# A change to a kernel

A Trainium2 kernel in Tile. Each change is traced through the code before it is run; then its result is given, and at the end why.

## The inputs

From the reference program:

~~~python
D_MODEL = 1024
BATCH = 1
SEQ = 128
DEPTH = 1
DEC_BATCH = 1
DEC_SEQ = 512
PAST_LEN = 256
GRID_W = 64
CHUNK = 128
N_RET_HEADS = 4
RET_DK = D_MODEL // 8
RET_DV = D_MODEL // 4
RET_QK = N_RET_HEADS * RET_DK
RET_V = N_RET_HEADS * RET_DV
N_SG_GROUPS = 4
SG_WIDTH = D_MODEL
SG_GROUP = SG_WIDTH // N_SG_GROUPS
D_FF = ((8 * D_MODEL // 3 + 127) // 128) * 128
N_MOD = 9
ROPE_THETA = 10000.0
EPS = 1e-6
IN_SIZES = (RET_QK, RET_QK, RET_V, RET_V, SG_WIDTH, SG_WIDTH, 2 * D_MODEL)
IN_WIDTH = sum(IN_SIZES)
IN_SPLITS = tuple(int(s) for s in np.cumsum(IN_SIZES)[:-1])
kernel_name = "hybrid_retention_gmlp_diffusion_step"
_first_inputs = setup_inputs
_narrow_inputs = setup_inputs
~~~

The reference program's inputs, by name, type and shape:

~~~text
x_prompt: float32 [1, 128, 1024]
x_sample: float32 [1, 512, 1024]
state_ret_fwd: float32 [1, 1, 4, 128, 256]
state_ret_bwd: float32 [1, 1, 4, 128, 256]
c: float32 [1, 1024]
c_ctx: float32 [1024]
w_ada: float32 [1, 1024, 9216]
b_ada: float32 [1, 9216]
g_norm: float32 [1, 6, 1024]
w_ffn1_in: float32 [1, 1024, 5632]
w_ffn1_out: float32 [1, 2816, 1024]
w_in: float32 [1, 1024, 7168]
ret_decay_logit: float32 [1, 2, 4]
g_ret: float32 [1, 1024]
w_ret_br: float32 [1, 1024, 1024]
g_sg: float32 [1, 1024]
b_sg: float32 [1, 1024]
w_sp: float32 [1, 4, 128, 128]
b_sp: float32 [1, 4, 128]
w_sg_br: float32 [1, 1024, 1024]
w_out: float32 [1, 1024, 1024]
w_ffn2_in: float32 [1, 1024, 5632]
w_ffn2_out: float32 [1, 2816, 1024]
~~~

## The kernel

This version passes the check below. Parts that the changes do not touch are left out, as marked.

~~~python
from collections import deque
from contextlib import ExitStack
import numpy as np
import concourse.bass as bass
import concourse.tile as tile
from concourse import mybir
from concourse._compat import with_exitstack
F32 = mybir.dt.float32
F32R = mybir.dt.float32r
I32 = mybir.dt.int32
BF16 = mybir.dt.bfloat16
AF = mybir.ActivationFunctionType
ALU = mybir.AluOpType
PSUM = bass.MemoryType.PSUM
# ... lines 15 to 25 stand in the diff
NAHEAD = 5
RING = 5
RAW = 3
PEP = (0, 1, 2, 4, 7)
COLS = {"A": (0, NA), "B": (NA, T)}
GROUPS = {"A": ((0, NA, 0),), "B": ((NA, LAT, 0), (LAT, T, 1))}
@with_exitstack
def hybrid_kernel(ctx, tc, xT, wada, smalls, win1, wout1, wgrp, wmix, win2, wout2,
                  s0f, s0b, gsg, bsg, wsp, bsp, rope, consts,
                  yT, nsf, nsb):
    nc = tc.nc
    ctx.enter_context(tc.manual_schedule())
    const = ctx.enter_context(tc.tile_pool(name="const", bufs=1))
    ring = ctx.enter_context(tc.tile_pool(name="ring", bufs=1))
    stat = ctx.enter_context(tc.tile_pool(name="stat", bufs=1))
    nrm = ctx.enter_context(tc.tile_pool(name="nrm", bufs=1))
    pm = ctx.enter_context(tc.tile_pool(name="pm", bufs=5, space=PSUM))
    px = ctx.enter_context(tc.tile_pool(name="px", bufs=3, space=PSUM))
    dram = ctx.enter_context(tc.tile_pool(name="dram", bufs=1, space=bass.MemoryType.DRAM))
# ... lines 45 to 98 stand in the diff
            else:
                hi, lo = (t[:, :w // P, where * P:(where + 1) * P] for t in (HH, HL))
            A.copy(hi, raw)
            (eng or (V if i % 2 else G)).tensor_tensor(lo, raw, r32(hi), op=ALU.subtract)
            wts[i] = (hi, lo)
            state["prep"] += 1
    def take(ahead=2, eng=None):
# ... lines 106 to 111 stand in the diff
    ones = const.tile([P, P], F32, name="ones")
    V.memset(ones, 1.0)
    mods = const.tile([P, 2, 72], F32, name="mods")
    small = const.tile([P, 152], F32, name="small")
    gn = small[:, 0:48].rearrange("p (i k) -> p i k", i=6)
    bada_s, gret_s, lgm = small[:, 48:120], small[:, 120:128], small[:, 128:136]
    cT = small[:, 136:152].rearrange("p (g k) -> p g k", g=2)
    sv = const.tile([P, 2, 6, KT], F32, name="sv")
    Dm = const.tile([P, NH, P], F32, name="Dm")
    Gfb = const.tile([P, NH, 2, P], F32, name="Gfb")
# ... lines 122 to 128 stand in the diff
    xscr = dram.tile([P, KT, T], F32, name="xscr")
    def newton_rsqrt(pool, dst, src, scale, tag):
        n = dst.shape[-1]
        v = pool.tile([P, 8], F32, tag="nv", name=f"nv{tag}", bufs=2)[:, :n]
        y = pool.tile([P, 8], F32, tag="ny", name=f"ny{tag}", bufs=2)[:, :n]
        t = pool.tile([P, 8], F32, tag="nt", name=f"nt{tag}", bufs=2)[:, :n]
        V.tensor_scalar(v, src, scale, EPS, op0=ALU.mult, op1=ALU.add)
        V.tensor_scalar(y.bitcast(I32), v.bitcast(I32), -0.5, float(0x5F3759DF), op0=ALU.mult, op1=ALU.add)
        V.tensor_scalar(v, v, -0.5, None, op0=ALU.mult)
        for it in range(3):
# ... lines 139 to 141 left out
            for b in range(n):
                c = slice(b, b + 1)
                V.scalar_tensor_tensor((dst if it == 2 else y)[:, c], t[:, c], 1.5, y[:, c], op0=ALU.add, op1=ALU.mult)
    def mm3(ps, w, h, ks, c0, c1, kk0=0, start=None, stop=None):
        whi, wlo = w
        hh, hl = h
        for n, k in enumerate(ks):
            wc = kk0 + n
            first = (n == 0) if start is None else (start and n == 0)
            last = (n == len(ks) - 1) if stop is None else (stop and n == len(ks) - 1)
            PE.matmul(ps, lhsT=whi[:, wc, :], rhs=hh[:, k, c0:c1], start=first, stop=False)
            PE.matmul(ps, lhsT=whi[:, wc, :], rhs=hl[:, k, c0:c1], start=False, stop=False)
            PE.matmul(ps, lhsT=wlo[:, wc, :], rhs=hh[:, k, c0:c1], start=False, stop=last)
    def tok_mm(ps, w, k, c):
        whi, wlo = w
        tk = slice(c * P, (c + 1) * P)
        PE.matmul(ps, lhsT=HH[:, k, tk], rhs=whi[:, k % 2, :], start=k == 0, stop=False)
        PE.matmul(ps, lhsT=HL[:, k, tk], rhs=whi[:, k % 2, :], start=False, stop=False)
        PE.matmul(ps, lhsT=HH[:, k, tk], rhs=wlo[:, k % 2, :], start=False, stop=k == KT - 1)
    class Norm:
# ... lines 162 to 168 left out
        def square(self, src, sq=None):
# ... lines 170 to 176 left out
        def add(self, sq, eng):
            if eng is PE:
                self.terms.append(sq)
            else:
                eng.tensor_tensor(self.acc, self.acc, sq, op=ALU.add)
        def colsum(self, cs=None):
            nb = self.n // P
            if cs is None:
                cs = px.tile([P, 512], F32, tag="px", name=f"cs{self.tag}")
# ... lines 186 to 190 left out
        def rsqrt(self):
            nb = self.n // P
# ... lines 193 to 197 left out
    def ntmp(pool, n, name):
        return pool.tile([P, NA], F32, tag="ntmp", name=name, bufs=5)[:, :n]
    def h_pre(pool, part, R, X, k, si, mi, tag, act=False):
        c0, c1 = COLS[part]
# ... lines 202 to 213 left out
        c0, c1 = COLS[part]
        eng.tensor_tensor(HL[:, k, c0:c1], hf, r32(HH[:, k, c0:c1]), op=ALU.subtract)
    def x_tile(pool, part, R, X, Y, k, si, tag):
        c0, c1 = COLS[part]
# ... lines 218 to 224 left out
    def ada_load(upto):
        while adas["dma"] < min(upto, 72):
            d = adas["dma"]
            if d < 16 and d % NWA >= WA:
                wa = (st_tiles + F1_tiles)[d % NWA - WA]
            else:
                wa = pa.tile([P, 1024], F32, tag="wa", name=f"wa{d}", bufs=WA)
# ... lines 232 to 236 left out
        V.tensor_tensor_reduce(out=jk, in0=adas[t], in1=cb[:, 0, :], scale=1.0, scalar=0.0,
                               op0=ALU.mult, op1=ALU.add, accum_out=mods[:, 0, ADA[t]:ADA[t] + 1])
    def ada_ctx(t):
        jk = pa.tile([P, 1024], BF16, tag="junk", name=f"junkc{t}", bufs=1)
        V.tensor_tensor_reduce(out=jk, in0=adas[t], in1=cb[:, 1, :], scale=1.0, scalar=0.0,
                               op0=ALU.mult, op1=ALU.add, accum_out=mods[:, 1, ADA[t]:ADA[t] + 1])
    def ada_step(n):
        for _ in range(n):
# ... lines 245 to 259 left out
    def mod_done(c):
        V.tensor_tensor(mods[:, :, c * 8:c * 8 + 8], mods[:, :, c * 8:c * 8 + 8],
                        bada_s[:, c * 8:c * 8 + 8].unsqueeze(1).to_broadcast([P, 2, 8]), op=ALU.add)
        if c in NORM_OF:
            i = NORM_OF[c]
            gb = gn[:, i, :].unsqueeze(1).to_broadcast([P, 2, KT])
            src = mods[:, :, c * 8:c * 8 + 8]
# ... lines 267 to 270 left out
    class Boundary:
        def __init__(self, X, Y, SRC, kt, accumulate, si, sn, mn, tag, spill=None, out=None, pre=()):
# ... lines 273 to 280 left out
        def run(self, script):
            for op in script.split():
                c, _, arg = op.partition(":")
                if c in "VG":
                    stream(state["prep"] + 1, ENG[c])
                elif c[0] in self.lead:
                    self.lead[c[0]](*([int(c[1:])] if c[1:] else []), *([int(x) for x in arg]))
                elif c[0] == "d":
                    self.pre[int(c[1])]()
                else:
                    p, k, e = c[1], c[2:3], c[3:]
                    getattr(self, "op_" + c[0])(p, *([int(k)] if k else []), *([ENG[e]] if e else []))
        def op_w(self, p, m, last=False):
# ... lines 294 to 302 left out
        def op_e(self, p, m):
            c0, c1 = COLS[p]
            y, ps = self.Y[:, m, c0:c1], self.t.pop(("m" + p, m))
            if self.accumulate:
                V.tensor_tensor(y, y, ps, op=ALU.add)
            else:
                A.copy(y, ps)
        def op_q(self, p, m):
            c0, c1 = COLS[p]
            self.t["q" + p, m] = self.n1[p].square(self.Y[:, m, c0:c1])
        def op_u(self, p, m, eng):
            self.n1[p].add(self.t.pop(("q" + p, m)), eng)
# ... lines 315 to 318 left out
        def op_s(self, p):
            self.n1[p].spread()
            if self.sn is not None:
                self.n2[p] = Norm(nrm, p, f"{self.tag}x{p}")
        def op_x(self, p, k):
            self.t["x" + p, k] = x_tile(nrm, p, self.n1[p].R, self.X, self.Y, k, self.si, self.tag)
        def op_p(self, p, k):
            c0, c1 = COLS[p]
            self.n2[p].square(self.X[:, k, c0:c1], self.t["x" + p, k])
        def op_y(self, p, k, eng):
            self.n2[p].add(self.t.pop(("x" + p, k)), eng)
        def op_o(self, p, k=None, single=False):
            c0, c1 = COLS[p]
            if k is None:
                SP.dma_start(self.spill[:, :, c0:c1], self.X[:, :, c0:c1])
# ... lines 334 to 339 stand in the diff
            self.n2[p].rsqrt()
        def op_S(self, p):
            self.n2[p].spread()
        def op_h(self, p, k, eng):
            self.t["h" + p, k] = h_pre(nrm, p, self.n2[p].R, self.X, k, self.sn, self.mn, self.tag, eng is A)
        def op_l(self, p, k, eng):
            h_post(p, self.t.pop(("h" + p, k)), k, eng)
        def op_z(self, p, k):
            for g0, g1, g in GROUPS[p]:
                y = self.Y[:, k, g0:g1]
                A.activation(y, y, AF.Copy, scale=sv[:, g, self.si, k:k + 1])
        def op_r(self, p):
            c0, c1 = COLS[p]
            r = self.t["r" + p] = self.n1[p].acc
            A.copy(r, self.n1[p].R[:, :c1 - c0])
        def op_g(self, p, k, eng):
            c0, c1 = COLS[p]
            y = self.Y[:, k, c0:c1]
            eng.tensor_tensor(y, y, self.n1[p].R[:, :c1 - c0] if eng is V else self.t["r" + p], op=ALU.mult)
        def op_f(self, p, k, eng):
            x = self.X[:, k, slice(*COLS[p])]
            eng.tensor_tensor(x, x, self.Y[:, k, slice(*COLS[p])], op=ALU.add)
    ENG = {"V": V, "G": G, "A": A, "P": PE, "s": True}
    H = (HH, HL)
# ... lines 364 to 370 stand in the diff
            A.activation(s, pa_, AF.Silu)
            V.tensor_tensor(s, s, pb_, op=ALU.mult)
            A.copy(hh[:, j, c0:c1], s)
            V.tensor_tensor(hl[:, j, c0:c1], s, r32(hh[:, j, c0:c1]), op=ALU.subtract)
        def blockB(f, j, w, later=False, free=False):
            psB = (px if free else pm).tile([P, 512], F32, tag="px" if free else "pm", name=f"pB{tag}{f}")
            def one():
                mm3(psB[:, 0:nb], w[0], H, range(KT), NA, T)
            def two():
                mm3(psB[:, nb:2 * nb], w[1], H, range(KT), NA, T)
                evac(f, j, "B", psB[:, :nb], psB[:, nb:2 * nb])
            if later:
                return [one, two]
# ... lines 384 to 390 stand in the diff
                pool, HID = opener()
                hh, hl = HID
                finish(lambda i: evac(i, i, "A", pss[2 * i][:, :NA], pss[2 * i + 1][:, :NA]))
                for i in range(2):
                    blockB(f + i, i, ws[2 * i:2 * i + 2], free=i == 0)
                    stream(state["use"] + 2 * i + 1)
                lead = list(zip(ws[4:], pss[4:]))
                f += 2
            while f < f1:
                pair = []
                for ab in "ab":
                    if lead:
                        pair.append(lead.pop(0))
                    else:
                        w, ps = take(), psum(f"p{ab}{tag}{f}")
                        mm3(ps[:, :NA], w, H, range(KT), 0, NA)
                        pair.append((w, ps))
                (wa, psa), (wb, psb) = pair
                evac(f, f - f0, "A", psa[:, :NA], psb[:, :NA])
                if defer and f == NF - 1:
                    state["hfree"] = True
                    deferred = blockB(f, f - f0, (wa, wb), True)
                else:
# ... lines 414 to 420 stand in the diff
                        c0, c1 = COLS[part]
                        ps = psum(f"po{tag}{p}{m}{part}")
                        mm3(ps[:, :c1 - c0], w, HID, range(f1 - f0), c0, c1)
                        if p == 0:
                            A.copy(Y[:, m, c0:c1], ps[:, :c1 - c0])
                        else:
# ... lines 427 to 432 stand in the diff
        d2 i dw2 d4 c0 c1 c2 q0 dw5 q1 q2 q3 c3 q4 q5 q6 d12 s1 T0:4 T1:48 d10 q7 A dx s0 T2 R G V T3:32 m0 h0
        m1 d3 s3 g0 H1 k0:0 V k0:1 dw1 g1 G k1:0 s2 T4:48 k0:2 V L6 L7 k1:1 m3 k1:2 h3 T5:8 k0:3 m2 k0:4 M7
        T8:48 H2 T9:24 l2 M6 k1:3 m4 h4 N1 g3 d16 L10 L11 N0 l4 m5 H5 k1:4 L12 M10 k2 N2 S6 L13 k3 k4 m6 M11
        T14:16 M12 S10 S7 S11 h6 M13 Y S13 T15:48 m7 Z h7 g5 b0 n5 b1 b2 S12 g6 n3 B0 b3 B1 g7 b4 B4 a5 B2 n6 C3
        k5 b6 k6 b7 C6 k7 C7 B5"""
    START2 = ""
    B1A = """
        V wA0 G mA0 G V eA0 wA2 qA0 V mA3 mA5 wA6 mA6 wA1 mA1 mA2 mA4 eA3 eA5 G eA6 qA5 uA5V eA2 eA1 qA3 qA2 qA1
        qA6 uA2V eA4 uA6G mA7 eA7 qA4 uA4G uA3G uA1G qA7 d0 uA7V cA nA G d1 sA xA2 xA3 xA0 xA5 G wB1 pA0 pA3 mB0
        yA3G mB1 mB4 eB1 xA1 pA5 pA1 pA2 xA4 eB0 xA6 xA7 pA6 qB0 pA4 yA5G yA2G yA1G eB4 yA6G pA7 yA7P wB3 wB5
        yA4P mB3 mB5 mB2 eB3 eB5 eB2 G qB4 qB3 qB2 qB1 qB5 uB3V uB5G uB2G uB4G CA NA mB6 eB6 V G qB6 uB6V SA
        hA0A mB7 uB1V eB7 lA0G qB7 uB7P hA1V lA1G hA2A lA2G cB nB k0:1 k0:2 k1:1 k1:2 sB k0:0 k2:2 k2:1 k1:0
        hA4A hA3A xB0"""
    B1B = """
# ... lines 447 to 450 left out
        k6:4 k7:4 oA oB V V E3 E4"""
    B2A = """
        V G V wA0 mA0 mA1 mA2 wA3 G eA1 mA3 wA4 eA0 G eA3 qA0 qA3 qA1 mA5 mA6 mA4 eA2 G eA6 eA5 eA4 qA4 qA2 mA7
        qA6 qA5 eA7 uA1V uA2V uA5V wB0 qA7 uA6V uA4V uA3V uA7V cA mB0 nA wB1 sA mB1 eB0 G xA0 xA2 G xA1 xA7 xA4
        xA3 wB5 pA0 eB1 pA2 pA1 yA1G yA2G mB5 mB3 xA6 xA5 pA4 qB0 eB5 mB2 pA7 eB3 pA3 qB1 eB2 pA6 qB2 pA5 yA4G
        uB1G mB4 yA6P yA3V yA7V yA5V V G G qB3 CA uB2V NA uB3V mB6 SA eB6 eB4 qB4 hA0V qB5 hA1V lA0V uB4G mB7
        uB5G lA1G qB6 G eB7 hA2V qB7 hA4A k0:0 uB6V lA2V uB7V k0:1 k0:2 k0:3 k1:3 k0:4 cB hA3A k1:2 k1:0 k1:4
        hA5A nB sB k2:2 lA5V xB2 xB0 xB4 lA3G lA4G xB3 pB0 k3:2 k2:3 k2:0 pB4 pB2 hA6A xB1 pB3 pB1 yB4G k3:3
        k1:1 k2:4 k4:2 k0:5 k2:1 yB1P k3:1 k3:4 yB2G yB3G lA6G xB6 xB7 xB5 k5:2 k3:0 k4:0 k4:4 k4:3 k1:5 k5:3
        pB7 pB6 pB5 yB6V yB5V hA7V yB7G lA7G k6:2 k2:5 CB k6:3 k5:4 k4:1 NB k7:2 SB k5:0 k7:3 k6:4 k5:1 k3:5
        k4:5 k6:1 k6:0 k7:1 k7:0 k5:5 k6:5 k7:5 k7:4"""
# ... lines 462 to 468 stand in the diff
        eB7 uB6V qB7 uB7P cB zB7 zB6 zB2 nB sB rB gB4G gB0V gB1V fB0V oB0s fB4G oB4s gB3V gB2V fB1G oB1s fB2V
        oB2s gB7V fB3G oB3s gB5V fB7G gB6V fB5V oB5s oB7s fB6V oB6s"""
    def decays(pool, dst):
        e = pool.tile([P, 8], F32, name="lg_e")
# ... lines 473 to 477 left out
        V.tensor_tensor(e, e, lgm, op=ALU.min)
        A.activation(e, e, AF.Exp)
        yield
        V.tensor_scalar(z, e, 2.0, None, op0=ALU.add)
        V.reciprocal(z, z)
        V.tensor_tensor(z, z, e, op=ALU.mult)
        V.tensor_tensor(z2, z, z, op=ALU.mult)
        V.memset(acc, 1.0 / 19)
        for n in (17, 15, 13, 11, 9, 7, 5, 3, 1):
            V.tensor_tensor(acc, acc, z2, op=ALU.mult)
            V.tensor_scalar(acc, acc, 1.0 / n, None, op0=ALU.add)
            if n in (15, 9):
                yield
        V.tensor_tensor(acc, acc, z, op=ALU.mult)
        V.tensor_scalar(lg, lgm, 0.0, None, op0=ALU.min)
        V.scalar_tensor_tensor(lg, acc, -2.0, lg, op0=ALU.mult, op1=ALU.add)
# ... lines 494 to 498 left out
        A.activation(gC, lg, AF.Exp, scale=float(P))
# ... lines 500 to 511 left out
        V.tensor_scalar(Gfb, Gfb, QS, None, op0=ALU.mult)
    with ExitStack() as es:
# ... lines 514 to 518 left out
        dst = pa.tile([P, 4, P], F32, name="dst")
# ... lines 520 to 527 left out
        pes = [px.tile([P, 512], F32, tag="px", name=f"adaps{i}") for i in range(2)]
        hfs, ws1, ps1, cps = {}, [], [], []
# ... lines 530 to 584 left out
        def o_k(k, us="01234"):
            for i in map(int, us):
                if len(ps1) == i:
                    ps1.append(psum(f"pAf1_{i}"))
                mm3(ps1[i][:, :NA], ws1[i], H, [k], 0, NA, kk0=k, start=k == 0, stop=k == KT - 1)
        OPS = {
            "c": o_c, "s": o_s, "q": o_q, "d": lambda *xs: [o_d(x) for x in xs], "T": o_T, "m": o_m, "S": o_S, "h": o_h, "H": lambda k: o_h(k, False), "b": o_b, "a": lambda k: o_b(k, True), "N": o_N, "k": o_k,
            "i": lambda: A.activation(cT, cT, AF.Silu),
            "V": lambda: ws1.append(take(0, V)),
            "G": lambda: ws1.append(take(0, G)),
            "L": ada_lat,
            "M": lambda t: G.tensor_tensor(adas[t], adas[t], cb[:, 1, :], op=ALU.mult),
            "X": ada_ctx,
            "l": lambda k: h_post("A", hfs[k], k, V),
            "g": lambda k: h_post("A", hfs[k], k, G),
            "B": lambda k: h_post("B", hfs[KT + k], k, G),
            "C": lambda k: h_post("B", hfs[KT + k], k, V),
            "n": lambda k: mod_first(k, 1),
            "A": lambda: (nxA.colsum(), nxA.rsqrt()), "R": nxA.spread,
            "Y": lambda: (nxB.colsum(pes[1][:, 256:512]), nxB.rsqrt()), "Z": nxB.spread,
        }
        def run(script):
            for op in script.split():
                arg = op[1:].split(":")
                OPS[op[0]](*([] if not arg[0] else [arg[0] if op[0] == "d" else int(arg[0])]), *arg[1:])
        def finish(evac):
            evac(0)
            evac(1)
# ... lines 613 to 619 stand in the diff
            cnt["n"] += 1
            if cnt["n"] == 1:
                cnt["dec"] = decays(pa, dst)
            next(cnt["dec"], None)
            if kind == 0:
                ada_step(2)
            elif cnt["n"] % 4:
                ada_step(1)
        def open_hidden():
# ... lines 629 to 635 stand in the diff
        state["nwx"] = 2
        b1 = Boundary(F0, F1, HID, kt, True, 1, 2, 3, "n1", spill=xscr, pre=deferred)
        g0 = range(state["use"], state["use"] + 5)
        state["use"] += 5
        pg0, pg1 = {}, {}
        def o_k0(k, *cs):
            for c in cs:
                if c not in pg0:
                    pg0[c] = psum(f"pg0{c}")
                tok_mm(pg0[c], wts[g0[k // 2]], k, c)
        def o_k1(k, *cs):
            for c in cs:
                if c not in pg1:
                    pg1[c] = psum(f"pg1{c}")
                tok_mm(pg1[c], wts[g0[4]], k, c)
        b1.lead = {"k": o_k0, "K": o_k1}
        b1.run(B1A)
    bg = deque()
    def bgrun(n=1):
        for _ in range(n):
            if bg:
                bg.popleft()()
    with tc.tile_pool(name="mix1", bufs=1, reuse_waits="tile") as ph:
        rp = ph.tile([P, 2, 4, 64], F32, name="rp")
        SP.dma_start(rp, rope)
        def head_evac(h):
            vs = {}
            def go(c, ps):
                if not vs:
                    vs["qk"] = ph.tile([P, NCK, 256], F32, tag="qk", name=f"qk{h}", bufs=1)
                A.copy(vs["qk"][:, c, :], ps[:, :256])
                vh, vl = vs[c] = [ph.tile([P, 256], F32R, tag="v" + x, name=f"v{x}{h}{c}", bufs=8) for x in "hl"]
                A.copy(vh, ps[:, 256:])
                if h == 0:
                    t = ntmp(nrm, 256, f"v{c}")
                    A.copy(t, ps[:, 256:])
                    G.tensor_tensor(vl, t, r32(vh), op=ALU.subtract)
                else:
                    V.tensor_tensor(vl, ps[:, 256:], r32(vh), op=ALU.subtract)
# ... lines 675 to 678 left out
        def head_tasks(h, v):
# ... lines 680 to 696 left out
            def s_kd():
                hi, lo = t["kd"] = [ph.tile([P, NCK, 2, P], F32R, tag=f"kd{i}", name=f"kd{h}{i}", bufs=1) for i in range(2)]
# ... lines 699 to 702 left out
            def s_tr(cs):
                def go():
                    ps = px.tile([P, 512], F32, tag="px", name=f"tr{h}{cs[0]}")
                    for n, c in enumerate(cs):
                        for j in range(2):
                            PE.transpose(ps[:, (2 * n + j) * P:(2 * n + j + 1) * P], qkv[:, c, j * P:(j + 1) * P], ident)
                    A.copy(t["qkT"][:, cs[0]:cs[-1] + 1].rearrange("p c j d -> p (c j d)"), ps[:, :len(cs) * 256])
# ... lines 710 to 715 left out
            def s_sc(cs):
                def go():
                    if "sT" not in t:
                        t["sT"] = [ph.tile([P, NCK, P], F32R, tag=f"sT{i}", name=f"sT{h}{i}", bufs=1) for i in range(2)]
                    ps = px.tile([P, 512], F32, tag="px", name=f"sc{h}{cs[0]}")
                    for n, c in enumerate(cs):
                        PE.matmul(ps[:, n * P:(n + 1) * P], lhsT=t["qkT"][:, c, 1, :], rhs=t["qkT"][:, c, 0, :], start=True, stop=True)
                    n = len(cs)
                    s = ntmp(nrm, n * P, f"sT{h}{cs[0]}").rearrange("p (c d) -> p c d", c=n)
                    hi, lo = (x[:, cs[0]:cs[0] + n, :] for x in t["sT"])
                    V.tensor_tensor(s, ps[:, :n * P].rearrange("p (c d) -> p c d", c=n),
                                    Dm[:, h, :].unsqueeze(1).to_broadcast([P, n, P]), op=ALU.mult)
                    A.copy(hi, s)
                    G.tensor_tensor(lo, s, r32(hi), op=ALU.subtract)
                return go
            def s_st(pairs):
                def go():
                    if "S" not in t:
                        t["S"] = ph.tile([P, 2, 3, 256], F32, tag="S", name=f"S{h}", bufs=1)
                    S = t["S"]
                    ps = px.tile([P, 512], F32, tag="px", name=f"ds{h}{pairs[0]}")
                    for n, (d, c) in enumerate(pairs):
                        mm3v(ps[:, n * 256:(n + 1) * 256], [x[:, c, d, :] for x in t["kd"]], v[c], True)
                    for n, (d, c) in enumerate(pairs):
                        pn = ps[:, n * 256:(n + 1) * 256]
                        if c == 4:
                            ns = ntmp(nrm, 256, f"ns{h}{d}")
                            A.copy(ns, pn)
                            SP.dma_start((nsf, nsb)[d][h], ns)
                            continue
                        to = c + 1 if d == 0 else c - 1
                        edge = 0 if d == 0 else 3
                        prev = t["st"][:, d, :] if c == edge else S[:, d, c - 1 + d, :]
                        V.scalar_tensor_tensor(S[:, d, to - 1 + d, :], prev, gC[:, d * NH + h:d * NH + h + 1], pn, op0=ALU.mult, op1=ALU.add)
                return go
            def s_pv(cs):
                def go():
                    if "rn" not in t:
                        t["rn"] = r32(ph.tile([P, NCK, 256], F32R, tag="kd0", name=f"rn{h}", bufs=1))
                    ps = px.tile([P, 512], F32, tag="px", name=f"pv{h}{cs[0]}")
                    for n, c in enumerate(cs):
                        o = ps[:, n * 256:(n + 1) * 256]
                        mm3v(o, [x[:, c, :] for x in t["sT"]], v[c], c == 4)
                        if c < 4:
                            sf = t["st"][:, 0, :] if c == 0 else t["S"][:, 0, c - 1, :]
                            sb = t["st"][:, 1, :] if c == 3 else t["S"][:, 1, c, :]
                            PE.matmul(o, lhsT=t["qs"][:, 0, c, :], rhs=sf, start=False, stop=False)
                            PE.matmul(o, lhsT=t["qs"][:, 1, c, :], rhs=sb, start=False, stop=True)
                    n = len(cs)
                    st6 = ph.tile([P, 2, 6], F32, tag="st6", name=f"st6{h}{cs[0]}", bufs=2)
                    mv = ph.tile([P, 2, 2], F32, tag="mv", name=f"mv{h}{cs[0]}", bufs=2)
                    for i in range(n):
                        V.bn_stats(st6[:, i, :], ps[:, i * 256:(i + 1) * 256])
                        V.bn_aggr(mv[:, i, :], st6[:, i, :])
                    rs = ph.tile([P, 2], F32, tag="rs2", name=f"rs{h}{cs[0]}", bufs=2)
                    newton_rsqrt(ph, rs[:, :n], mv[:, :n, 1], 1.0, f"pv{h}{cs[0]}")
                    for i, c in enumerate(cs):
                        V.tensor_scalar(t["rn"][:, c, :], ps[:, i * 256:(i + 1) * 256], mv[:, i, 0:1], rs[:, i:i + 1],
                                        op0=ALU.subtract, op1=ALU.mult)
                return go
            def s_rt(cs):
                def go():
                    n = len(cs)
                    ps = px.tile([P, 512], F32, tag="px", name=f"rt{h}{cs[0]}")
                    for a in range(2):
                        for i, c in enumerate(cs):
                            o = (a * n + i) * P
                            PE.transpose(ps[:, o:o + P], t["rn"][:, c, a * P:(a + 1) * P], ident)
                    A.copy(F0[:, 2 * h:2 * h + 2, cs[0] * P:(cs[-1] + 1) * P], ps[:, :2 * n * P].rearrange("p (a t) -> p a t", a=2))
# ... lines 785 to 790 left out
        ahead = {1: (wts[g0[4]], pg1)}
# ... lines 792 to 816 left out
        def vs_evac(j):
            def go(c, ps):
                o = VS[:, c, j * 512:(j + 1) * 512]
                A.activation(o, ps, AF.Gelu_apprx_tanh)
                V.bn_stats(vst[:, c, j, :], o)
# ... lines 822 to 825 left out
    with tc.tile_pool(name="mix2", bufs=1, reuse_waits="tile") as ph:
        ZH = ph.tile([P, KT, T], F32R, name="ZH")
        ZL = ph.tile([P, KT, T], F32R, name="ZL")
        Z = (ZH, ZL)
# ... lines 830 to 836 left out
        def load_gb(i):
            gb.append(ph.tile([P, 512], F32, tag="gb", name=f"gb{i}", bufs=2))
# ... lines 839 to 844 left out
        def ln_step(f, c):
            def go():
                o = VS[:, c, f * 512:(f + 1) * 512]
                V.tensor_scalar(o, o, vmv[:, c, 0:1], vrs[:, c:c + 1], op0=ALU.subtract, op1=ALU.mult)
                V.tensor_tensor(o, o, gb[2 * f], op=ALU.mult)
                G.tensor_tensor(o, o, gb[2 * f + 1], op=ALU.add)
                if f == 0 and c == NCK - 1:
                    load_gb(2)
                    load_gb(3)
            return go
        bg.extend(ln_step(f, c) for f in range(2) for c in range(NCK))
        def tmp640(name):
            return ph.tile([P, T], F32, tag="t640", name=name, bufs=3)
        def split(dst, m, s):
            A.copy(dst[0][:, m, :], s)
            V.tensor_tensor(dst[1][:, m, :], s, r32(dst[0][:, m, :]), op=ALU.subtract)
        def one(w, src, name, mid=None):
            psA = pm.tile([P, 512], F32, tag="pm", name=name + "A")
# ... lines 863 to 865 left out
            psB = pm.tile([P, 512], F32, tag="pm", name=name + "B")
# ... lines 867 to 875 left out
                ps = px.tile([P, 512], F32, tag="px", name=f"sp{m}{part}")
# ... lines 877 to 883 left out
        for m in range(KT):
            psA, psB = one(take(), H, f"u{m}")
# ... lines 886 to 892 left out
        for m in range(KT):
            w1, w2 = take(), take()
            g1 = one(w2, H, f"gs{m}", (lambda: sp_step(7)) if m == 0 else None)
            s1 = one(w1, Z, f"sg{m}")
            s = tmp640(f"ts{m}")
            for i, part in enumerate("AB"):
                c0, c1 = COLS[part]
                A.activation(s[:, c0:c1], g1[i], AF.Sigmoid)
                V.tensor_tensor(F1[:, m, c0:c1], s[:, c0:c1], s1[i], op=ALU.mult)
        for m in range(KT):
            g1 = one(take(), H, f"g{m}")
            s = tmp640(f"tg{m}")
            for i, part in enumerate("AB"):
                c0, c1 = COLS[part]
                A.activation(s[:, c0:c1], g1[i], AF.Silu)
            V.scalar_tensor_tensor(s, F0[:, m, :], gret_s[:, m:m + 1], s, op0=ALU.mult, op1=ALU.mult)
            split(Z, m, s)
        for m in range(KT):
            g1 = one(take(), H, f"gr{m}")
            for i, part in enumerate("AB"):
                c0, c1 = COLS[part]
                A.activation(F0[:, m, c0:c1], g1[i], AF.Sigmoid)
        for m in range(KT):
            r1 = one(take(), Z, f"rt{m}")
            s = tmp640(f"tr{m}")
            for i, part in enumerate("AB"):
                c0, c1 = COLS[part]
                V.tensor_tensor(s[:, c0:c1], F0[:, m, c0:c1], r1[i], op=ALU.mult)
# ... lines 921 to 930 stand in the diff
            for i in us:
                if len(ps2) == i:
                    ps2.append(psum(f"pAf2_{i}") if i < NAHEAD else px.tile([P, 512], F32, tag="px", name=f"pAf2_{i}"))
# ... lines 934 to 946 stand in the diff
        return np.ascontiguousarray(a.reshape(-1, P).T)
    def mtile(w):
        k, n = w.shape
        return w.reshape(k // P, P, n // P, P).transpose(2, 1, 0, 3).reshape(n // P, P, k)
    d = {}
    x = np.concatenate([inp["x_sample"][0], inp["x_prompt"][0]], axis=0)
    d["xT"] = x.T.reshape(KT, P, T).transpose(1, 0, 2)
    direct = np.isin(np.arange(72), [c * 8 + k for k in PEP for c in (0, 1)])[:, None, None]
    d["wada"] = np.where(direct, mtile(inp["w_ada"][0]), inp["w_ada"][0].T.reshape(72, P, 1024))
    d["smalls"] = np.concatenate([
        inp["g_norm"][0].reshape(48, P).T, feat(inp["b_ada"][0]), feat(inp["g_ret"][0]),
        np.broadcast_to(inp["ret_decay_logit"][0].reshape(1, 8), (P, 8)),
        feat(inp["c"][0]), feat(inp["c_ctx"])], axis=1)
    for i in (1, 2):
        w = inp[f"w_ffn{i}_in"][0]
        t = mtile(w)
        d[f"win{i}"] = t.reshape(2, NF, P, 1024).transpose(1, 0, 2, 3).reshape(2 * NF, P, 1024)
        d[f"wout{i}"] = mtile(inp[f"w_ffn{i}_out"][0])
# ... lines 965 to 968 left out
    d["wgrp"] = np.stack([g.reshape(4, 2, P, 512).transpose(0, 2, 1, 3).reshape(4, P, 1024) for g in grp])
# ... lines 970 to 972 left out
    d["wmix"] = np.concatenate([u, np.stack([sg, gs], axis=1).reshape(16, P, 1024), gt, gr, rb, wo])
# ... lines 974 to 987 left out
        np.eye(P, dtype=f32), P - 1 - j, j, j, j,
# ... lines 989 to 993 left out
def kernel(**inputs):
# ... lines 995 to 999 left out
    for name in _INS:
        a = host[name]
        arrays[f"in_{name}_dram"] = a
        args.append(nc.dram_tensor(f"in_{name}_dram", a.shape, mybir.dt.from_np(a.dtype), kind="ExternalInput").ap())
    for i, shape in enumerate(_OUTS):
        args.append(nc.dram_tensor(f"out_{i}_dram", shape, F32, kind="ExternalOutput").ap())
# ... lines 1006 to 1008 left out
    yT, nsf, nsb = (np.asarray(r.results[0][f"out_{i}_dram"]) for i in range(3))
# ... lines 1010 to 1012 left out
~~~

## The check

Each version is built for the chip and then run in the instruction-level simulator with its race detector on. The run must end, and the outputs must be finite and agree with the reference within bounds. A version can fail by a data race, a semaphore race, a deadlock, NaN or inf, wrong values, a read of memory that it has not written, or a refusal by the build. The simulator fills memory that was never written with NaN and refuses most reads of bytes that still belong to an earlier tile. Tile gives a tile its slot at its first write; tiles of one tag take their slots in the order in which the code first writes them, while other ready work may be reordered; a deadlock over slots is found when the kernel is built.

## Change 1, to the kernel above

~~~diff
--- before.py
+++ after.py
@@ -15,11 +15,13 @@
 P = 128
 KT = 8
 T = 640
+HT = T // 2
 NA = 384
 LAT = 512
 DFF = 2816
 NF = DFF // P
-PARTS = ((0, 5), (5, 10), (10, 16), (16, 22))
+PARTS1 = ((0, 5), (5, 10), (10, 16), (16, 22))
+PARTS2 = ((0, 4), (4, 8), (8, 12), (12, 15), (15, 18), (18, 22))
 NH = 4
 NCK = 5
 EPS = 1e-6
@@ -45,54 +47,115 @@
     V, A, G, PE, SP = nc.vector, nc.scalar, nc.gpsimd, nc.tensor, nc.sync
     def r32(ap):
         return ap.bitcast(F32)
-    order = []
-    def ffn_order(win, wout, defer):
-        for p, (f0, f1) in enumerate(PARTS):
+    src, steps, last = [], [], []
+    def plain(ap, w, j, where=None):
+        steps.append(("plain", len(src), w, j, where))
+        last.append(len(steps) - 1)
+        src.append((ap, w))
+    def seven(apa, apb):
+        for n in range(7):
+            steps.append(("seven", len(src), n))
+        last.extend([len(steps) - 1] * 2)
+        src.extend([(apa, KT * P), (apb, KT * P)])
+    def ffn_order(win, wout, parts, defer, split):
+        for p, (f0, f1) in enumerate(parts):
             for f in range(f0, f1):
+                if f >= split:
+                    seven(win[2 * f], win[2 * f + 1])
+                    continue
                 for ab in range(2):
-                    order.append((win[2 * f + ab], KT * P, P, None))
+                    plain(win[2 * f + ab], KT * P, P)
             for m in range(KT):
                 where = None
-                if p == len(PARTS) - 1:
+                if p == len(parts) - 1:
                     if defer:
                         where = None if m < 3 else "wx" if m >= 6 else m - 3
-                    elif m >= RING:
-                        where = "wx"
-                order.append((wout[m, :, f0 * P:f1 * P], (f1 - f0) * P, P, where))
-    ffn_order(win1, wout1, True)
+                    else:
+                        where = "half"
+                plain(wout[m, :, f0 * P:f1 * P], (f1 - f0) * P, P, where)
+    ffn_order(win1, wout1, PARTS1, True, NF)
     for g in range(6):
         for u in range(4):
-            order.append((wgrp[g, u], KT * P, 512, None))
+            plain(wgrp[g, u], KT * P, 512)
     for i in range(56):
-        order.append((wmix[i], KT * P, P, "wx" if i >= 48 + RING else None))
-    ahead2 = len(order) + NAHEAD
-    ffn_order(win2, wout2, False)
-    order[ahead2] = order[ahead2][:3] + ("wx",)
+        plain(wmix[i], KT * P, P, "wx" if i >= 48 + RING else None)
+    ahead2 = len(steps) + NAHEAD
+    ffn_order(win2, wout2, PARTS2, False, PARTS2[0][1])
+    steps[ahead2] = steps[ahead2][:4] + ("wx",)
+    more_raw = next(s[1] for s in steps if s[0] == "seven")
     raws, wts = {}, {}
-    state = {"dma": 0, "prep": 0, "use": 0, "hfree": False, "cap": NAHEAD}
+    state = {"dma": 0, "prep": 0, "use": 0, "hfree": False, "cap": NAHEAD, "half": None}
     def load(upto):
-        while state["dma"] < min(upto, max(NAHEAD, state["prep"] + RAW), state["cap"]):
+        while state["dma"] < min(upto, state["cap"], len(src)):
             i = state["dma"]
-            src, w, _, _ = order[i]
+            if i >= NAHEAD and last[i - RAW - (i >= more_raw + RAW)] >= state["prep"]:
+                return
+            ap, w = src[i]
             if RAW <= i < NAHEAD:
                 raw = F1_tiles[5 - NAHEAD + i]
+            elif i >= more_raw and (i - more_raw) % (RAW + 1) == RAW:
+                raw = state["sv"].tile([P, KT * P], F32, tag="raw", name=f"raw{i}", bufs=1)
             else:
                 raw = ring.tile([P, KT * P], F32, tag="raw", name=f"raw{i}", bufs=RAW)
-            SP.dma_start(raw[:, :w], src)
+            SP.dma_start(raw[:, :w], ap)
             raws[i] = raw
             state["dma"] += 1
+    def ring_pair(name):
+        return [ring.tile([P, KT * P], F32R, tag="w" + x, name=f"w{x}{name}", bufs=RING) for x in ("hi", "lo")]
+    def half_slot(i, w):
+        if state["half"] is None:
+            state["half"] = pair = ring_pair(f"s{i}")
+            o = 0
+        else:
+            pair, o, state["half"] = state["half"], 512, None
+        return [x[:, o:o + w].rearrange("p (k j) -> p k j", j=P) for x in pair]
+    S7 = {"add": (None, "V", "V", None, "G", None, "G"), "lo": ("V", "V", "V", "G", "V", "G", "V")}
+    def seven_step(i, r, n):
+        wa, wb = raws[r], raws[r + 1]
+        a11, a12, a21, a22 = wa[:, :512], wa[:, 512:], wb[:, :512], wb[:, 512:]
+        def add(dst, x, y):
+            ENG[S7["add"][n]].tensor_tensor(dst, x, y, op=ALU.add)
+            return dst
+        if n == 0:
+            s = a11
+        elif n == 1:
+            s = state["s1"] = add(state["sv"].tile([P, 512], F32, tag="s1", name=f"s1_{i}", bufs=1), a21, a22)
+        elif n == 2:
+            s = state["s2"] = add(state["sv"].tile([P, 512], F32, tag="s2", name=f"s2_{i}", bufs=1), state["s1"], a11)
+        elif n == 3:
+            s = a12
+        elif n == 4:
+            s = add(a21, a21, a11)
+        elif n == 5:
+            s = a22
+        else:
+            s = add(a12, a12, state["s2"])
+        s = s.rearrange("p (k j) -> p k j", j=P)
+        hi, lo = half_slot(i, 512)
+        A.copy(hi, s)
+        ENG[S7["lo"][n]].tensor_tensor(lo, s, r32(hi), op=ALU.subtract)
+        if n == 6:
+            del raws[r], raws[r + 1]
+        return hi, lo
     def stream(upto, eng=None):
-        while state["prep"] < min(upto, len(order)):
-            load(len(order))
+        while state["prep"] < min(upto, len(steps)):
+            load(len(src))
             i = state["prep"]
-            _, w, j, where = order[i]
+            kind, r, *more = steps[i]
+            if kind == "seven":
+                wts[i] = seven_step(i, r, *more)
+                state["prep"] += 1
+                continue
+            w, j, where = more
             if isinstance(where, int) and not state["hfree"]:
                 return
             view = lambda t: t[:, :w].rearrange("p (k j) -> p k j", j=j)
-            raw = view(raws.pop(i))
-            if where is None:
-                hi = view(ring.tile([P, KT * P], F32R, tag="whi", name=f"whi{i}", bufs=RING))
-                lo = view(ring.tile([P, KT * P], F32R, tag="wlo", name=f"wlo{i}", bufs=RING))
+            raw = view(raws.pop(r))
+            if where == "half":
+                hi, lo = half_slot(i, w)
+            elif where is None:
+                state["half"] = None
+                hi, lo = map(view, ring_pair(i))
             elif where == "wx":
                 hi = view(state["wx"].tile([P, KT * P], F32R, tag="wxh", name=f"whi{i}", bufs=state["nwx"]))
                 lo = view(state["wx"].tile([P, KT * P], F32R, tag="wxl", name=f"wlo{i}", bufs=state["nwx"]))
@@ -106,6 +169,9 @@
         i = state["use"]
         state["use"] += 1
         stream(i + 1 + ahead, eng)
+        return wts.pop(i)
+    def take_seven(i):
+        stream(i + 7)
         return wts.pop(i)
     cst = const.tile([P, P + 4], F32, name="cst")
     ident, dv = cst[:, 0:P], cst[:, P:P + 4]
@@ -122,7 +188,8 @@
     kdv = const.tile([P, NH, 2], F32, name="kdv")
     gC = const.tile([P, 2 * NH], F32, name="gC")
     F0 = stat.tile([P, KT, T], F32, name="F0")
-    F1 = stat.tile([P, KT, T], F32, name="F1")
+    f1_cm = tc.tile_pool(name="pf1", bufs=1)
+    F1 = f1_cm.__enter__().tile([P, KT, T], F32, name="F1")
     F1_tiles = [F1.rearrange("p k t -> p (k t)")[:, i * 1024:(i + 1) * 1024] for i in range(5)]
     HH = stat.tile([P, KT, T], F32R, name="HH")
     HL = stat.tile([P, KT, T], F32R, name="HL")
@@ -334,6 +401,9 @@
             else:
                 k0 = k if single else k - 1
                 SP.dma_start(self.out[:, k0:k + 1, c0:c1], self.X[:, k0:k + 1, c0:c1])
+        def op_j(self, p):
+            c0, c1 = COLS[p]
+            SP.dma_start(self.X[:, :, c0:c1], self.spill[:, :, c0:c1])
         def op_C(self, p):
             self.n2[p].colsum()
         def op_N(self, p):
@@ -364,7 +434,7 @@
     nb = T - NA
     def psum(name):
         return pm.tile([P, 512], F32, tag="pm", name=name)
-    def ffn(opener, Y, tag, lead, bgs, defer=False):
+    def ffn(opener, Y, tag, lead, bgs, parts, defer=False):
         def evac(f, j, part, pa_, pb_):
             c0, c1 = COLS[part]
             s = ntmp(nrm, c1 - c0, f"s{tag}{f}{part}")
@@ -384,7 +454,7 @@
             one()
             two()
         deferred = []
-        for p, (f0, f1) in enumerate(PARTS):
+        for p, (f0, f1) in enumerate(parts):
             f = f0
             if p == 0:
                 ws, pss, finish = lead
@@ -414,7 +484,7 @@
                     blockB(f, f - f0, (wa, wb))
                 bgs(0)
                 f += 1
-            if p < len(PARTS) - 1:
+            if p < len(parts) - 1:
                 for m in range(KT):
                     w = take()
                     for part in "AB":
@@ -427,6 +497,152 @@
                             V.tensor_tensor(Y[:, m, c0:c1], Y[:, m, c0:c1], ps[:, :c1 - c0], op=ALU.add)
                     bgs(1)
         return f1 - f0, HID, deferred
+    def right_forms(pool, h):
+        hh, hl = h
+        q = KT // 2
+        th = [pool.tile([P, q, HT], F32R, name=f"th{n}") for n in range(4)]
+        tl = [pool.tile([P, q, HT], F32R, name=f"tl{n}") for n in range(4)]
+        todo = []
+        def make(k):
+            t = {}
+            def block(name, kk, c, eng):
+                def go():
+                    t[name] = pool.tile([P, HT], F32, tag="b" + name, name=f"b{name}{k}", bufs=2 if name in ("11", "22") else 1)
+                    eng.tensor_tensor(t[name], r32(hh[:, kk, c * HT:(c + 1) * HT]), r32(hl[:, kk, c * HT:(c + 1) * HT]), op=ALU.add)
+                return go
+            def form(n, f, to, x, y, eng):
+                def go():
+                    a, b = t[x], t[y]
+                    if f:
+                        V.scalar_tensor_tensor(t[to], a, -1.0, b, op0=ALU.mult, op1=ALU.subtract)
+                    else:
+                        V.tensor_tensor(t[to], a, b, op=ALU.subtract)
+                    A.copy(th[n][:, k, :], t[to])
+                    eng.tensor_tensor(tl[n][:, k, :], t[to], r32(th[n][:, k, :]), op=ALU.subtract)
+                return go
+            return [block("11", k, 0, V), block("12", k, 1, G), block("22", q + k, 1, V), form(2, 0, "22", "22", "12", V),
+                    form(0, 0, "12", "11", "12", V), form(1, 1, "11", "22", "11", V), block("21", q + k, 0, G),
+                    form(3, 1, "21", "11", "21", V)]
+        for k in range(q):
+            todo += make(k)
+        right = [(lambda k, n=n: (th[n][:, k, :], tl[n][:, k, :])) for n in range(4)]
+        at = lambda kk, c: lambda k: (hh[:, kk + k, c * HT:(c + 1) * HT], hl[:, kk + k, c * HT:(c + 1) * HT])
+        return [at(0, 0), right[0], right[1], at(q, 0), right[2], right[3], at(q, 1)], todo
+    def ffn7(HID, Y, tag, lead, open_forms, tasks, parts):
+        hh, hl = HID
+        ws, pss, finish = lead
+        NE = len(ws)
+        def run_tasks(n):
+            for _ in range(n):
+                if tasks:
+                    tasks.popleft()()
+        def put(j, c0, c1, s):
+            A.copy(hh[:, j, c0:c1], s)
+            V.tensor_tensor(hl[:, j, c0:c1], s, r32(hh[:, j, c0:c1]), op=ALU.subtract)
+        def evac(j, part, pa_, pb_):
+            c0, c1 = COLS[part]
+            s = ntmp(nrm, c1 - c0, f"s{tag}{j}{part}")
+            A.activation(s, pa_, AF.Silu)
+            V.tensor_tensor(s, s, pb_, op=ALU.mult)
+            put(j, c0, c1, s)
+        def out_part(p, n):
+            for m in range(KT):
+                w = take()
+                for part in "AB":
+                    c0, c1 = COLS[part]
+                    ps = psum(f"po{tag}{p}{m}{part}")
+                    mm3(ps[:, :c1 - c0], w, HID, range(n), c0, c1)
+                    if p == 0:
+                        A.copy(Y[:, m, c0:c1], ps[:, :c1 - c0])
+                    else:
+                        V.tensor_tensor(Y[:, m, c0:c1], Y[:, m, c0:c1], ps[:, :c1 - c0], op=ALU.add)
+                    run_tasks(3)
+        f0, f1 = parts[0]
+        pairs = list(zip(ws, pss))
+        finish(lambda i: evac(i, "A", pss[2 * i][:, :NA], pss[2 * i + 1][:, :NA]))
+        forms = close = None
+        for j in range(f1 - f0):
+            if j >= 2:
+                while len(pairs) < 2 * j + 2:
+                    w, ps = take(), psum(f"p{tag}{j}{len(pairs) % 2}")
+                    mm3(ps[:, :NA], w, H, range(KT), 0, NA)
+                    pairs.append((w, ps))
+                evac(j, "A", pairs[2 * j][1][:, :NA], pairs[2 * j + 1][1][:, :NA])
+            psB = (px if j == 0 else pm).tile([P, 512], F32, tag="px" if j == 0 else "pm", name=f"pB{tag}{j}")
+            for i in range(2):
+                mm3(psB[:, i * nb:(i + 1) * nb], pairs[2 * j + i][0], H, range(KT), NA, T)
+                run_tasks(2)
+            evac(j, "B", psB[:, :nb], psB[:, nb:2 * nb])
+            if j < 2:
+                stream(state["use"] + 2 * j + 1)
+            if 2 * j + 2 == NE:
+                forms, close = open_forms()
+        out_part(0, f1 - f0)
+        run_tasks(len(tasks))
+        def seven(f, j):
+            X, Yb, Z = {}, {}, {}
+            t = {}
+            base = state["use"]
+            state["use"] += 7
+            def prod(n, box, name, first):
+                whi, wlo = take_seven(base + n)
+                if first:
+                    box[0] = psum(f"{name}{tag}{f}")[:, :HT]
+                ps = box[0]
+                for k in range(KT // 2):
+                    hi, lo = forms[n](k)
+                    PE.matmul(ps, lhsT=whi[:, k, :], rhs=hi, start=first and k == 0, stop=False, skip_group_check=True)
+                    PE.matmul(ps, lhsT=whi[:, k, :], rhs=lo, start=False, stop=False, skip_group_check=True)
+                    PE.matmul(ps, lhsT=wlo[:, k, :], rhs=hi, start=False, stop=k == KT // 2 - 1, skip_group_check=True)
+            def tmp(name):
+                t[name] = ntmp(nrm, HT, f"{name}{tag}{f}")
+                return t[name]
+            def q0():
+                prod(0, X, "X", True)
+                A.copy(tmp("p1"), X[0])
+            def q1():
+                prod(1, Z, "Z", True)
+            def q2():
+                prod(2, X, "X", False)
+                A.copy(tmp("u2"), X[0])
+            def q3():
+                prod(3, Yb, "Y", True)
+                s = tmp("s1")
+                V.tensor_tensor(s, t["p1"], Yb[0], op=ALU.add)
+                A.activation(s, s, AF.Silu)
+            def q4():
+                prod(4, X, "X", False)
+                A.copy(tmp("u3"), X[0])
+                V.tensor_tensor(tmp("b2"), t["u3"], Z[0], op=ALU.add)
+            def q5():
+                prod(5, X, "X", False)
+                V.scalar_tensor_tensor(t["s1"], X[0], -1.0, t["s1"], op0=ALU.mult, op1=ALU.mult)
+                put(j, 0, HT, t["s1"])
+            def q6():
+                prod(6, Z, "Z", False)
+                V.tensor_tensor(t["u2"], t["u2"], Z[0], op=ALU.add)
+                A.activation(t["u2"], t["u2"], AF.Silu)
+                V.scalar_tensor_tensor(t["b2"], t["b2"], -1.0, t["u2"], op0=ALU.mult, op1=ALU.mult)
+                put(j, HT, T, t["b2"])
+            return q0, q1, q2, q3, q4, q5, q6
+        for p, (f0, f1) in enumerate(parts):
+            if p == 0:
+                continue
+            held = ()
+            for f in range(f0, f1):
+                q = seven(f, f - f0)
+                q[0]()
+                for g in held:
+                    g()
+                for g in q[1:5]:
+                    g()
+                held = q[5:]
+            for g in held:
+                g()
+            if p < len(parts) - 1:
+                out_part(p, f1 - f0)
+        close()
+        return f1 - f0
     WA = 2
     NWA = 12
     START1 = """
@@ -462,7 +678,7 @@
     B2B = """
         hB1V hB7V hB0A hB2V hB3V hB4A lB2V lB3V lB0V hB5V lB7G lB1G hB6V lB6V lB4G E1 E0 lB5G"""
     B3 = """
-        G V mA1 G V eA1 G G mA0 eA0 qA0 mA3 mA2 mA5 mA4 eA2 eA4 eA5 mA6 eA3 mA7 qA5 qA3 qA1 qA4 zA3 zA4 zA0 uA3V
+        G V mA1 G V eA1 G G mA0 eA0 G V jA jB qA0 mA3 mA2 mA5 mA4 eA2 eA4 eA5 mA6 eA3 mA7 qA5 qA3 qA1 qA4 zA3 zA4 zA0 uA3V
         eA6 eA7 uA1G uA4G qA6 qA2 uA2G uA5V uA6V zA2 zA6 qA7 uA7V mB0 mB1 cA mB3 mB4 nA eB0 eB3 eB1 sA rA zA7
         qB0 zA1 qB1 mB2 mB5 mB6 eB4 gA4V fA4V gA3V fA3G gA2G fA2G gA6V fA6G uB1V gA7V fA7G gA0G fA0G eB2 eB5 qB3
         zA5 zB1 qB2 zB0 qB5 qB4 zB3 gA5V fA5V uB4V gA1G fA1G oA7 oA1 oA5 oA3 eB6 uB5V uB3V uB2V mB7 qB6 zB5 zB4
@@ -613,7 +829,7 @@
             run(START2)
             SP.dma_start(dst.rearrange("p n j -> p (n j)"), consts[:, P + 4:5 * P + 4])
             adas["use"] = 16
-            state["cap"] = len(order)
+            state["cap"] = len(src)
         run(START1)
         cnt = {"n": 0}
         def bgs(kind):
@@ -629,7 +845,7 @@
             st_cm.__exit__(None, None, None)
             p = es.enter_context(tc.tile_pool(name="ffn1", bufs=1, reuse_waits="tile"))
             return p, (p.tile([P, 6, T], F32R, name="hidh1"), p.tile([P, 6, T], F32R, name="hidl1"))
-        kt, HID, deferred = ffn(open_hidden, F1, "f1", (ws1, ps1, finish), bgs, True)
+        kt, HID, deferred = ffn(open_hidden, F1, "f1", (ws1, ps1, finish), bgs, PARTS1, True)
         ada_step(72)
         ada_cm.__exit__(None, None, None)
         state["wx"] = es.enter_context(tc.tile_pool(name="wx1", bufs=1, side="right", reuse_waits="tile"))
@@ -921,10 +1137,13 @@
             V.tensor_tensor(s, s, F1[:, m, :], op=ALU.add)
             split(H, m, s)
     with ExitStack() as es:
-        state["wx"], state["nwx"] = es.enter_context(tc.tile_pool(name="wx2", bufs=1, reuse_waits="tile")), 3
+        ph = es.enter_context(tc.tile_pool(name="ffn2", bufs=1, side="right", reuse_waits="tile"))
+        state["sv"] = es.enter_context(tc.tile_pool(name="sv", bufs=1, side="right", reuse_waits="tile"))
+        wx_cm = tc.tile_pool(name="wx2", bufs=1, side="right", reuse_waits="tile")
+        state["wx"], state["nwx"] = wx_cm.__enter__(), 3
         SP.dma_start(F1[:, :, 0:NA], xscr[:, :, 0:NA])
         SP.dma_start(F1[:, :, NA:T], xscr[:, :, NA:T])
-        b2 = Boundary(F1, F0, H, KT, False, 3, 4, 6, "n3")
+        b2 = Boundary(F1, F0, H, KT, False, 3, 4, 6, "n3", spill=xscr)
         first, ps2 = state["use"], []
         state["use"] += NAHEAD + 1
         def o_k2(k, *us):
@@ -934,13 +1153,24 @@
                 mm3(ps2[i][:, :NA], wts[first + i], H, [k], 0, NA, kk0=k, start=k == 0, stop=k == KT - 1)
         b2.lead = {"k": o_k2}
         b2.run(B2A)
-        ph = es.enter_context(tc.tile_pool(name="ffn2", bufs=1, reuse_waits="tile"))
-        HID = (ph.tile([P, 6, T], F32R, name="hidh2"), ph.tile([P, 6, T], F32R, name="hidl2"))
+        HID = (ph.tile([P, 4, T], F32R, name="hidh2"), ph.tile([P, 4, T], F32R, name="hidl2"))
+        tasks = deque()
         def finish2(evac):
             b2.lead["E"] = evac
             b2.run(B2B)
-        kt, _, _ = ffn(lambda: (ph, HID), F0, "f2", ([wts[first + i] for i in range(NAHEAD + 1)], ps2, finish2), lambda kind: None)
-        b3 = Boundary(F1, F0, HID, kt, True, 5, None, None, "n5", out=yT)
+            b2.run("oA oB")
+            f1_cm.__exit__(None, None, None)
+        def open_forms():
+            wx_cm.__exit__(None, None, None)
+            cm = tc.tile_pool(name="forms", bufs=1, reuse_waits="tile")
+            fm = cm.__enter__()
+            forms, todo = right_forms(fm, H)
+            tasks.extend(todo)
+            return forms, lambda: cm.__exit__(None, None, None)
+        kt = ffn7(HID, F0, "f2", ([wts[first + i] for i in range(NAHEAD + 1)], ps2, finish2), open_forms, tasks, PARTS2)
+        fx = es.enter_context(tc.tile_pool(name="pf1b", bufs=1, reuse_waits="tile"))
+        X2 = fx.tile([P, KT, T], F32, name="X2")
+        b3 = Boundary(X2, F0, HID, kt, True, 5, None, None, "n5", spill=xscr, out=yT)
         b3.run(B3)
 def _layout(inp):
     def feat(a):
~~~

### Trace

Step 1. Hunks in order.
- Constants: `HT = 320`, `PARTS1` as before, `PARTS2` with six parts.
- Streaming: `order` becomes `src` (DMAs) and `steps` (preparations). A "seven" is two sources and seven half-width weights. `half_slot` puts two halves in one `whi`/`wlo` pair (`RING` = 5). A fourth raw buffer comes from `state["sv"]`.
- `take_seven`: `stream(i + 7)`, then a pop.
- `F1` moves to its own pool `pf1`. `op_j` reloads X from `xscr`.
- `ffn` gets `parts`. New: `right_forms` (th/tl, b11..b22) and `ffn7` (pm banks X, Z, Y; ntmp).
- `B3` gains `G V jA jB`. `cap` becomes `len(src)`.
- Tail: pools `ffn2`, `sv`, `wx2` on the right side, spill by `oA oB`, `pf1` closed, `forms` opened, `X2` at the end.

Step 2. Is the seven-product algebra right? Take A21 = -a21 and A22 = -a22. Right[0] is b11-b12, right[1] is -(b22-b12)-b11, right[2] is b22-b12, and right[3] is (b22-b12+b11)-b21. `form(2..)` reads "12" before `form(0..)` overwrites it, and `form(0..)` reads "11" before `form(1..)` does. The products give X = P1, +P6, +P7, then C21; Z = P5, then +P3; Y = P2. C21 and C22 come out negated, and the `-1.0` in `q5` and `q6` undoes that. In-place `a21` (n=4) and `a12` (n=6) come after their plain reads at n=1 and n=3. The values agree.

Step 3. PSUM accumulation. X starts at n=0 with `start=first and k == 0`; n=2, 4, 5 add without start. The bank belongs to X alone, so no other start clears its written-bits. The Trainium skill's PSUM page allows a synchronised read in mid-group, and Tile orders `A.copy(tmp("p1"), X[0])` before product 2. 320 fp32 columns fit one bank. Each Vector instruction has only one PSUM tensor input, and G reads SBUF only. Banks: X, Z, Y, and the next X make at most four live of five. Closed.

Step 4. Raw slots. `load` stops if `last[i - RAW - (i >= more_raw + RAW)] >= state["prep"]`. For the first pair r = more_raw: r, r+1, r+2 need last[r-3], last[r-2], last[r-1]; r+3 needs last[r-1] and sits in `sv`. r+4 needs last[r], which is step 6 of the pair. Ring raws then reuse i-4. For the plain step after a pair the raw is present too, since i-4 has been prepared. Closed.

Step 5. ntmp: p1, u2, s1, u3, b2 are five tiles in five slots. The next p1 is written before held `q5`, `q6`, but its slot is the old p1, last read in `q3`. Closed.

Step 6. Pools. Right stack: `ffn2`, `sv`, `wx2`; `wx_cm` leaves first, after j=2 has read weight 5 (`2 * j + 2 == NE`, 6). `pf1` is the top of the left stack when closed, after the `hB` reads and the `oA oB` spills are issued. `X2` is written by `jA jB` before any `f` operation. The total space cannot be formed, since the `Norm` tiles are left out; the ffn2 phase grows by 1536 bytes (77312 against 75776).

Step 7. Part 0 of `ffn7`. `stream(state["use"] + 2 * j + 1)`: after j=0, weight 6 takes slot 0; after j=1, weights 7 and 8 take slots 1 and 2, all read. `take()` looks two ahead: the weight five places back has been read. Closed.

Step 8. Does `stream(i + 7)` stay inside five ring pairs? In the middle of a part: at `q[0]` of the next f, halves base+5 through base2+6 are nine halves, five pairs; the pair five back ended by base+4 and is read. That holds for either parity.

Step 9. Same question at the last f of part 1 (4..8). Its offset is 3*7 = 21, odd, so the pairs are A=(previous 6, 0), B=(1,2), C=(3,4), D=(5,6). Steps b+7 onward are out weights with `where` None, and each takes a whole pair by `ring_pair(i)`. `stream(i + 7)` has no bound at the part's end:
- prod 1: p7 reuses the pair before A, read.
- prod 2: p8 reuses A, read.
- prod 3: p9 reuses B, read.
- prod 4: p10 reuses C, whose half 4 is read by the matmuls issued just afterwards.
- prod 5: p11 reuses D, whose halves 5 and 6 are both still unread.
- prod 6: p12 reuses p7's pair.

The source for p12 is loadable, because src i-4 is p8, already prepared; nothing in `load` holds it back.

Step 10. Do these waits close a cycle? p10 only waits for product 4 on PE, which needs nothing from A behind p10. p11 is first written by `A.copy(hi, raw)`, issued before products 5 and 6. It waits for both. Product 6 adds to Z, and Z's earlier read is by V for `b2`, which needs `A.copy(tmp("u3"), X[0])`, issued in `q4` before p11's copy. Product 5 and 6 therefore can run, unless V is blocked; p11's V subtraction follows. No cycle there.

Step 11. p12: its `A.copy` must wait until p7 is read. p7 is read first by `out_part(p, n)` at m=0, whose `mm3` runs over `range(4)` of HID, j=3 included. HID j=3, columns HT..T, is written by `put(j, HT, T, t["b2"])` in `q6`, after `A.activation(t["u2"], t["u2"], AF.Silu)` and `A.copy(hh[...])`. Both are issued on A after p12's copy, which stands in `take_seven(base + 6)` at the head of `q6`. So p12's copy waits for PE, PE waits for the hidden write, and that write stands behind p12's copy on the in-order Scalar queue (the Trainium skill gives that queue as strict FIFO). Only moving the Silu and the copy ahead of p12 could break the ring; the kernel enters `tc.manual_schedule()`, whose name indicates the written order, though its definition is not printed.

Step 12. Other parts. Part (12,15) has last offset 14, even: pairs (0,1), (2,3), (4,5), (6,-), so p10 already reuses (4,5) before products 4 and 5, and product 5 follows `A.copy(u3)` behind p10 on A: a cycle again. The last part uses "half" out weights, so p7..p14 fill four pairs and fit.

Step 13. Weighing. Algebra, banks, raws and pools close. The ring overrun at the end of part 1 is certain by count: six whole-pair out weights prepared ahead into five pairs. In written order it is a slot deadlock, which the build would find before any value is computed. The remaining doubts are whether the scheduler may move the later A work forward, and the unformed space total. The forecast is a deadlock over `whi`/`wlo`.

Verdict before the run: it deadlocks (chance of passing: 22 in 100).

### Result

The version deadlocked.

~~~text
DeadlockException: Deadlock detected!
Tile whi205_12560 (needed by I-12562, InstTensorCopy from kernel.py::164) is waiting for a slot of tag 'whi' of pool 'ring' (bufs=5); all of that tag's slots are held by whi200_12456, whi201_12475, whi202_12495, whi203_12517, whi204_12539.
Tile raw189_12693 (needed by I-12694, InstDMACopy from kernel.py::100) is waiting for a slot of tag 'raw' of pool 'ring' (bufs=3); all of that tag's slots are held by raw185_12493, raw186_12515, raw188_12558.
If the tiles on a line above must be live at the same time, raise bufs= for their tag or give some of them another tag.
  line 1236, in kernel: with tile.TileContext(nc) as tc:
~~~

## Trying a fix

Step 11 found this ring: whi205 is its p12, and whi200 to whi204 are p7 to p11, all still unread. The raw189 line only follows, since raw185 feeds step 205. The bound needed in `take_seven` also covers the three-`f` parts of step 12.

~~~diff
--- before.py
+++ after.py
@@ -172,5 +172,8 @@
         return wts.pop(i)
     def take_seven(i):
-        stream(i + 7)
+        upto = i + 7
+        while steps[upto - 3][-1] is None:
+            upto -= 1
+        stream(upto)
         return wts.pop(i)
     cst = const.tile([P, P + 4], F32, name="cst")
~~~

At most two whole-pair weights are now prepared before a part's products end. At either parity they take pairs whose products were issued earlier, and `out_part` prepares the rest through `take()`. The "half" weights of the last part are not `None`, so their lookahead stays and fits. Raw loading depends only on `prep` and keeps its order. The remaining risks are a later slot cycle, an error at the `X2` reload that the deadlock hid, or the space total. Chance of passing: 80 in 100.

The patched version passed the check.

The run confirms that the patched version builds and agrees with the reference in the simulator; it was not run on a chip. The patch cures the fault. It gives up only lookahead: the third to sixth output weights of parts 1 to 4 now wait for `take()` in `out_part`. The pass covers the three-`f` parts with the bound in place; that they needed it rests on the count.

## Why change 1 failed

The rule comes from Tile: when all of its tag's slots are held, a new tile waits until an old tile of its tag is released, and under `tc.manual_schedule()` an instruction queued behind a waiting one on the same engine waits with it. A copy must therefore not wait for a reader that itself waits, directly or through other engines, for an instruction behind that copy on the copy's engine. Before the change every weight in the ring took its slots alone, and where `take(ahead=2)` prepared them it kept three weights of the five ring places in view, so the place due for reuse had already been read.

On a chip. The build stops while the instructions are being ordered, so no program exists and nothing reaches a chip.

The trace in hindsight. The forecast was right. Steps 9 and 11 decided it: the pair-by-pair count to p12, and the in-order Scalar queue ahead of the Silu and the hidden write. One detail of step 10 is false: p11 is step 204, an even number, so `V if i % 2 else G` puts its subtraction on G and not on V. The conclusion of that step, no cycle at p11, stands.

Step 11 left open whether `tc.manual_schedule()` keeps the written order, since its definition is not printed; the result settles that no reordering saved it. Step 6 left the space total unformed; the patched version, with the same pools, fits.

Step 12 named a second cycle in part (12, 15), p10 over halves 4 and 5. It was not seen, because the build stopped earlier. The patched version lacks it: `take_seven` goes no further than p8 there, and p10 is prepared in `out_part`, after all the products are issued.

To carry over. When weights of two sizes share one ring and are prepared a fixed number of steps ahead, count the slots at the switch from half to whole. Check that no prepared copy waits for a reader that needs, as an input or to free a buffer it writes, an instruction issued behind that copy on the copy's engine.
